# A change to a kernel

A Trainium2 kernel in Tile. Each change is traced through the code before it is run; then its result is given, and at the end why.

## The inputs

From the reference program:

~~~python
D_MODEL = 1024
BATCH = 1
SEQ = 512
DEPTH = 2
GRID_W = 64
ROPE_THETA = 10000.0
EPS = 1e-6
Q_BLOCK = 128
MLA_HEADS = 8
MLA_Q_LORA = 256
MLA_KV_LORA = 128
MLA_NOPE = 64
MLA_ROPE = 32
MLA_V = 64
MLA_QK = MLA_NOPE + MLA_ROPE
GQA_HEADS = 8
GQA_KV_HEADS = 2
GQA_HEAD_DIM = 64
POOL_WINDOWS = (2, 4, 8, 16)
POOL_GROUPS = 4
POOL_GROUP = 128
POOL_WIDTH = POOL_GROUPS * POOL_GROUP
N_BRANCH = 3
MLA_OUT = MLA_HEADS * MLA_V
GQA_OUT = GQA_HEADS * GQA_HEAD_DIM
D_FF = 2816
CONV_W = 3
IN_SIZES = (MLA_Q_LORA, MLA_KV_LORA, MLA_ROPE,
            GQA_HEADS * GQA_HEAD_DIM, GQA_KV_HEADS * GQA_HEAD_DIM, GQA_KV_HEADS * GQA_HEAD_DIM,
            POOL_WIDTH, N_BRANCH * D_MODEL)
IN_WIDTH = (MLA_Q_LORA + MLA_KV_LORA + MLA_ROPE
            + (GQA_HEADS + 2 * GQA_KV_HEADS) * GQA_HEAD_DIM
            + POOL_WIDTH + N_BRANCH * D_MODEL)
kernel_name = 'hybrid_mla_gqa_pool_convffn_encoder'
_drawn_inputs = setup_inputs
def setup_inputs(seed: int = 0) -> dict:
    key = jax.random.key(seed)
    ks = jax.random.split(key, 24)
    f32 = jnp.float32
    def dense(k, shape, fan_in):
        return jax.random.normal(k, shape, f32) * (fan_in ** -0.5)
    def gain(k, shape):
        return 1.0 + 0.1 * jax.random.normal(k, shape, f32)
    L = DEPTH
    conv_center = jnp.zeros((CONV_W, 1), f32).at[CONV_W // 2].set(1.0)
    return {
        'x': jax.random.normal(ks[0], (BATCH, SEQ, D_MODEL), f32),
        'attn_norm_g': gain(ks[1], (L, D_MODEL)),
        'w_in': dense(ks[2], (L, D_MODEL, IN_WIDTH), D_MODEL),
        'mla_q_norm_g': gain(ks[3], (L, MLA_Q_LORA)),
        'mla_w_uq': dense(ks[4], (L, MLA_Q_LORA, MLA_HEADS * MLA_QK), MLA_Q_LORA),
        'mla_kv_norm_g': gain(ks[5], (L, MLA_KV_LORA)),
        'mla_w_ukv': dense(ks[6], (L, MLA_KV_LORA, MLA_HEADS * (MLA_NOPE + MLA_V)), MLA_KV_LORA),
        'mla_q_head_g': gain(ks[7], (L, MLA_QK)),
        'mla_k_head_g': gain(ks[8], (L, MLA_QK)),
        'gqa_q_head_g': gain(ks[9], (L, GQA_HEAD_DIM)),
        'gqa_k_head_g': gain(ks[10], (L, GQA_HEAD_DIM)),
        'pool_w': dense(ks[11], (L, POOL_GROUPS, POOL_GROUP, POOL_GROUP), POOL_GROUP),
        'pool_scale': gain(ks[12], (L, POOL_WIDTH)),
        'w_branch_mla': dense(ks[13], (L, MLA_OUT, D_MODEL), MLA_OUT),
        'w_branch_gqa': dense(ks[14], (L, GQA_OUT, D_MODEL), GQA_OUT),
        'w_branch_pool': dense(ks[15], (L, POOL_WIDTH, D_MODEL), POOL_WIDTH),
        'w_out': dense(ks[16], (L, D_MODEL, D_MODEL), D_MODEL),
        'ffn_norm_g': gain(ks[17], (L, D_MODEL)),
        'ffn_w_up': dense(ks[18], (L, D_MODEL, 2 * D_FF), D_MODEL),
        'ffn_conv_w': conv_center[None] + 0.3 * jax.random.normal(ks[19], (L, CONV_W, 2 * D_FF), f32),
        'ffn_conv_b': 0.01 * jax.random.normal(ks[20], (L, 2 * D_FF), f32),
        'ffn_w_down': dense(ks[21], (L, D_FF, D_MODEL), D_FF),
    }
def setup_inputs(seed=0):
    import zlib
    import numpy as np
    out = dict(_drawn_inputs(seed))
    spreads = {}
    factors = {'mla_q_norm_g': 7.654,
     'mla_kv_norm_g': 4.207,
     'mla_q_head_g': 6.963,
     'mla_k_head_g': 6.554,
     'gqa_q_head_g': 8.0,
     'gqa_k_head_g': 8.0,
     'ffn_conv_b': 5.543}
    for name, (base, spread) in spreads.items():
        noise = np.random.default_rng([zlib.crc32(name.encode()), seed]).standard_normal(out[name].shape)
        drawn = base * np.exp(spread * noise) if base else spread * noise
        out[name] = __import__('jax').numpy.asarray(drawn.astype(out[name].dtype))
    for name, factor in factors.items():
        out[name] = (out[name] * factor).astype(out[name].dtype)
    return out
~~~

## The kernel

This version passes the check below. Parts that the changes do not touch are left out, as marked.

~~~python
import heapq
from contextlib import ExitStack
import numpy as np
import concourse.bass as bass
import concourse.tile as tile
from concourse import mybir
from concourse._compat import with_exitstack
F32 = mybir.dt.float32
F32R = mybir.dt.float32r
I32 = mybir.dt.int32
AF = mybir.ActivationFunctionType
ALU = mybir.AluOpType
AX = mybir.AxisListType
PSUM = bass.MemoryType.PSUM
P = 128
T = 512
D = 1024
KC = D // P
L = 2
EPS = 1e-6
GRID_W = 64
D_FF = 2816
FC = D_FF // P
WINDOWS = (2, 4, 8, 16)
SLOT = 512
NSLOT = 47
WIDE = 528
NWIDE = 5
RAW = 3
EXTRA = (("q", 2, (2, 5)), ("n", 2, (6, 7)), ("v", 1, (2, 5)))
# ... lines 31 to 36 stand in the diff
END = object()
RSQRT_BITS = 1597463007.0
SLACK = 35
# ... lines 40 to 45 stand in the diff
PRM_AG, PRM_FG, PRM_PS, PRM_CQ, PRM_CKV = 0, 8, 16, 20, 22
PRM_W0 = 23
PRM_W1 = PRM_W0 + 2 * FC
PRM_W2 = PRM_W1 + 2 * FC
PRM_B = PRM_W2 + 2 * FC
PRM_MQ = PRM_B + 2 * FC
NPRM = PRM_MQ + 2
C_ID, C_CG, C_SG, C_CM, C_SM, C_EDGE, C_GRP, C_SEL = 0, 128, 384, 640, 768, 896, 960, 1088
NCST = C_SEL + 16
def _order(br):
    r, lag = [], LAG[br]
    for m in range(KC + lag):
        r += [(k, pos.index(m)) for k, b, pos in EXTRA if b == br and m in pos]
        if m < KC:
            r.append(("g", m))
        if m >= lag:
            r.append(("b", m - lag))
    return r
# ... lines 64 to 70 stand in the diff
    return r + [T] * (2 * KC) + [T] * (4 * FC) + [T] * (2 * FC)
def _stream():
    pieces, slots = [], []
    for wd in _widths() * L:
        if len(slots) <= KC or slots[-1] + wd > 1024:
            slots.append(0)
        pieces.append((len(slots) - 1, slots[-1], wd))
        slots[-1] += wd
    return pieces, slots
class Filler:
    def __init__(self, gen, total):
        self.gen, self.total, self.done = gen, total, 0
    def step(self):
        if self.done < self.total:
            next(self.gen)
            self.done += 1
            return True
        return False
    def upto(self, target):
        while self.done < min(self.total, round(target)):
            self.step()
    def finish(self):
        self.upto(self.total)
        for _ in self.gen:
            raise AssertionError("more units than said")
class Clock:
    SEM = 0.15
    def __init__(self):
        self.now, self.n, self.heap, self.busy = 0.0, 0, [], False
        self.fin, self.free, self.ready = 0.0, {}, {}
        self.source = self.last = None
    def at(self, dt, fn):
        heapq.heappush(self.heap, (self.now + dt, self.n, fn))
        self.n += 1
    def took(self, engine, cost):
        start = self.now + (0.0 if self.source is None else 0.13 if self.source == engine else self.SEM)
        self.free[engine] = max(start, self.free.get(engine, 0.0)) + cost
        self.last = engine
        self.fin = max(self.fin, self.free[engine])
    def pop(self):
        t, _, fn = heapq.heappop(self.heap)
        keep, self.now = self.now, t
# ... lines 113 to 116 left out
        self.now = keep
    def to(self, t):
        if self.busy:
            return
        while self.heap and self.heap[0][0] <= max(t, self.now):
            self.pop()
        self.now = max(t, self.now)
    def done(self, *key):
        self.ready[key] = self.fin + self.SEM
    def need(self, *keys):
        for k in keys:
            while k not in self.ready:
                self.pop()
            self.to(self.ready[k])
    def has(self, *keys):
        return all(self.ready.get(k, 1e9) <= self.now for k in keys)
    def chain(self, *steps, after=0.2):
        def go(n, source=None):
            if n == len(steps):
                return
            keys, fn = steps[n] if isinstance(steps[n], tuple) else ((), steps[n])
            late = [self.ready.get(k, self.now + 0.5) for k in keys]
            if late and max(late) > self.now:
                self.at(max(late) - self.now, lambda: go(n))
                return
            self.fin, self.source, self.last = self.now, source, None
            fn()
            source, self.source = self.last, None
            self.at(max(0.0, self.fin - self.now), lambda: go(n + 1, source))
        self.at(after, lambda: go(0))
# ... lines 147 to 149 left out
class Engine:
    TABLE = {AF.Exp: 2, AF.Tanh: 2, AF.Silu: 3}
    def __init__(self, ck, eng, kind):
        self.ck, self.eng, self.kind, self.table = ck, eng, kind, 0
    def _count(self, ap, per, fixed):
# ... lines 155 to 157 left out
        self.ck.took(self.kind, fixed + per * n)
    def activation(self, out, in_, func, **k):
        t = self.TABLE.get(func)
        if t and t != self.table and not (t == 2 and func is AF.Tanh and self.table == 3):
            self.table = t
            self.ck.took(self.kind, 1.28)
        self._count(out, 0.00084, 0.09 + 0.09 * (len(k) > 0))
        return self.eng.activation(out, in_, func, **k)
# ... lines 166 to 176 left out
    def tensor_scalar(self, out, *a):
        self._count(out, *((0.0043, 0.2) if self.kind == "Pool" else (0.00055, 0.07)))
        return self.eng.tensor_scalar(out, *a)
# ... lines 180 to 185 left out
    def transpose(self, out, in_):
        self._two(out)
        return self.eng.transpose(out, in_)
# ... lines 189 to 192 left out
def trunk(ctx: ExitStack, tc: tile.TileContext, x, w, prm, gb, cst, out):
    nc = tc.nc
    ctx.enter_context(tc.manual_schedule())
    ck = Clock()
    at, need, done, chain = ck.at, ck.need, ck.done, ck.chain
    V, A, G = Engine(ck, nc.vector, "DVE"), Engine(ck, nc.scalar, "ACT"), Engine(ck, nc.gpsimd, "Pool")
# ... lines 199 to 221 left out
    def ps(tag):
        while not banks[tag]:
            ck.pop()
        ck.to(heapq.heappop(banks[tag]))
# ... lines 226 to 228 left out
    def soonest(*tags):
        for t in tags:
            while not banks[t]:
                ck.pop()
        return min(tags, key=lambda t: banks[t][0])
    def free(tag):
        heapq.heappush(banks[tag], ck.fin + ck.SEM)
# ... lines 236 to 241 left out
    def w_dma():
        i = st["dma"]
        t = slot("raw") if i < KC else rawp.tile([P, 1024], F32, tag="raw", name=f"raw{i}")
# ... lines 245 to 247 left out
    def w_split():
# ... lines 249 to 253 left out
        ck.fin = ck.now
        if j == 0:
            V.tensor_copy(hi[:, :wd], r)
        else:
            A.activation(hi[:, :wd], r, AF.Copy)
        e = V if j < KC + 3 else pick(W_BIAS, ck.fin + ck.SEM)
        ck.free[e.kind] = max(ck.free.get(e.kind, 0.0), ck.fin + ck.SEM)
# ... lines 261 to 264 left out
    def pick(bias, t=0.0):
        t = max(t, ck.now)
        dve, pool = (max(t, ck.free.get(e, 0.0)) for e in ("DVE", "Pool"))
# ... lines 268 to 283 left out
    def mm(o, lhsT, rhs, start, stop):
        PE.matmul(o, lhsT=lhsT, rhs=rhs, start=start, stop=stop)
        ck.to(ck.now + max(0.107, rhs.shape[-1] / 2370.0))
    def turn(o, src):
        PE.transpose(o, src, ident)
        ck.to(ck.now + 0.107)
# ... lines 290 to 293 left out
    XM = cp.tile([P, KC, T], F32, tag="XM", name="XM")
    HH = cp.tile([P, KC, T], F32R, tag="HH", name="HH")
    HL = cp.tile([P, KC, T], F32R, tag="HL", name="HL")
    unit = cp.tile([P, P], F32R, tag="unit", name="unit")
    C = cp.tile([P, NCST], F32, tag="C", name="C")
    xsp = dp.tile([KC, P, T], F32, tag="xsp", name="xsp")
# ... lines 300 to 304 left out
    for l in range(L):
        t = cp.tile([P, NPRM], F32, tag=f"prm{l}", name=f"prm{l}")
        prms.append(t)
    def split(hi, lo, src, scale=None, eng=None):
        steps = []
        if scale is None:
            steps.append(lambda: A.activation(hi, src, AF.Copy))
            steps.append(lambda: (eng or V).tensor_tensor(lo, src, f(hi), ALU.subtract))
        else:
            steps.append(lambda: A.activation(hi, src, AF.Copy, scale=scale))
            steps.append(lambda: V.scalar_tensor_tensor(lo, src, scale, f(hi), ALU.mult, ALU.subtract))
        return steps
    def norm_steps(gen, kc, g, sq):
# ... lines 318 to 320 left out
        def hi():
            A.activation(hh, xk, AF.Copy, scale=g)
            if sq is not None:
                A.activation(t[:, :T], xk, AF.Square)
        def lo():
            V.scalar_tensor_tensor(hl, xk, g, f(hh), ALU.mult, ALU.subtract)
            done("H", gen, kc)
        def add():
            if kc > 0:
                G.tensor_tensor(sq[:, :T], sq[:, :T], t[:, :T], ALU.add)
            done("sq", gen, kc)
        return [hi, lo, add]
    def rsqrt_steps(a, n, key, eng=None):
        if n == 8:
            return [lambda: G.tensor_tensor(a, a, bc(mhalf, [P, 8]), ALU.pow), lambda: done(*key)]
        y = small("y0", [P, 32])[:, :n]
        t = small("yt", [P, 32])[:, :n]
        def newton(to):
            if eng:
                eng.tensor_tensor(t, y, a, ALU.mult)
                eng.tensor_tensor(t, t, y, ALU.mult)
                eng.tensor_scalar(t, t, -0.5, 1.5, ALU.mult, ALU.add)
                eng.tensor_tensor(to, t, y, ALU.mult)
                return
            V.tensor_tensor(t, y, a, ALU.mult)
            V.scalar_tensor_tensor(t, t, -0.5, y, ALU.mult, ALU.mult)
            V.scalar_tensor_tensor(to, t, 1.5, y, ALU.add, ALU.mult)
        def guess():
            V.tensor_scalar(y.bitcast(I32), a.bitcast(I32), -0.5, RSQRT_BITS, ALU.mult, ALU.add)
        def go():
            guess()
            for to in (y, y, a):
                newton(to)
        if eng:
            return [guess, *[lambda to=to: newton(to) for to in (y, y, a)], lambda: done(*key)]
        return [go, lambda: done(*key)]
    def norm_begin(gen, sq):
        t, part = slot("sqT"), small("prt", [P, 16])
        parts[gen] = part
        chain(([("sq", gen, kc) for kc in range(KC)], lambda: V.transpose(t[:, :T], sq[:, :T])),
# ... lines 361 to 367 stand in the diff
        mm(s2[:, :16], C[:, C_GRP:C_GRP + P], parts.pop(gen), True, True)
        a, a4 = small("fac", [P, 16]), small("fac4", [P, 16])
        rt, rbc = out["rt"], out["rbc"] = small("rt", [P, 4]), slot("rbc")
        def mean():
            V.tensor_scalar(a, s2[:, :16], 1.0 / D, EPS, ALU.mult, ALU.add)
            free("S")
        def tokens():
            V.tensor_tensor(a4, a, C[:, C_SEL:C_SEL + 16], ALU.mult)
            V.tensor_reduce(rt, a4.rearrange("p (b g) -> p b g", g=4), AX.X, ALU.add)
            done("rt", gen)
        def rows():
            V.transpose(rbc[:, :T].rearrange("p (j r) -> p j r", r=32), bc(a.unsqueeze(2), [P, 16, 32]))
            done("rbc", gen)
        chain(mean, lambda: G.tensor_tensor(a, a, bc(mhalf, [P, 16]), ALU.pow), tokens, rows, after=0.3)
    def copy(out, in_, psum=True, bias=C_BIAS):
        n = 1
        for d in out.shape[1:]:
            n *= d
        act = max(ck.now, ck.free.get("ACT", 0.0)) + 0.09 + 0.00084 * n
        dve = max(ck.now, ck.free.get("DVE", 0.0)) + 0.07 + (0.00105 if psum else 0.00053) * n
        if dve + bias < act:
            V.tensor_copy(out, in_, psum)
        else:
            A.activation(out, in_, AF.Copy)
    parts = {}
    def bc(ap, shape):
        return ap.to_broadcast(shape)
    def rope_steps(dst, src, cs, sn, shape, half, eng2, eng=None):
        hold = []
        def parts():
# ... lines 398 to 403 left out
            hold.append(t2v)
# ... lines 405 to 413 left out
        return [parts, add]
    def layer(l, sq, xsrc):
        pr = prms[l]
        G1, G2 = 2 * l, 2 * l + 1
# ... lines 418 to 423 left out
        gcol = small("gcol", [P, 1], bufs=1)
        def tables():
            V.tensor_tensor(gcol[0:96], pr[0:96, PRM_MQ:PRM_MQ + 1], pr[0:96, PRM_MQ + 1:PRM_MQ + 2], ALU.mult)
            V.tensor_scalar(gcol[0:64], gcol[0:64], 96.0 ** -0.5, None, ALU.mult)
            V.tensor_scalar(gt[:, 0:128], gt[:, 0:128], 64.0 ** -0.5, None, ALU.mult)
            V.tensor_scalar(gt[:, 256:384], gt[:, 256:384], 96.0 ** -0.5, None, ALU.mult)
            for tb, o in zip(tabs, (0, 128)):
                for i, c0 in ((0, C_CG), (1, C_SG)):
                    G.tensor_tensor(
                        tb[:, 256 * i:256 * i + 256].rearrange("p (b f) -> p b f", b=4),
                        C[:, c0:c0 + 256].rearrange("p (b f) -> p b f", b=4),
                        bc(gt[:, None, o + 64 * i:o + 64 * i + 64], [P, 4, 64]), ALU.mult)
            for n, (o, c0) in enumerate(((256 + 64, C_CM), (352, C_SM), (384 + 64, C_CM), (480, C_SM))):
                G.tensor_tensor(
                    tabm[:, 128 * n:128 * n + 128].rearrange("p (b f) -> p b f", b=4),
                    C[:, c0:c0 + 128].rearrange("p (b f) -> p b f", b=4),
                    bc(gt[:, None, o:o + 32], [P, 4, 32]), ALU.mult)
        if l:
            at(8.0, tables)
        else:
# ... lines 444 to 450 stand in the diff
                if st["use"] == 1:
                    for n, (x_, w_) in enumerate(((HH, wh), (HL, wh), (HH, wl))):
                        for b in range(4):
                            mm(banks[b][:, :wd], x_[:, kc, b * P:b * P + P], w_[:, :wd], n == 0, False)
                    continue
                for b in range(4):
                    bs = slice(b * P, b * P + P)
                    mm3(banks[b][:, :wd], HH[:, kc, bs], HL[:, kc, bs], wh[:, :wd], wl[:, :wd],
                        kc == 0, kc == KC - 1)
        def feat_major(acc, gen):
            for kc in range(KC):
                if kc:
                    yield
                if kc % 4 == 0:
                    wh, wl = wnext()
                need(("H", gen, kc))
                ws = slice((kc % 4) * P, (kc % 4) * P + P)
                mm3(acc, wh[:, ws], wl[:, ws], HH[:, kc, :], HL[:, kc, :], kc == 0, kc == KC - 1)
        def run(gen):
            for _ in gen:
                pass
        nrm = {}
        ltags = ("acc", "acc", "ST", "ST")
        latb = [ps(t) for t in ltags]
        norm_begin(G1, sq)
        tok_major(latb, 384)
        def rtok(b):
            return nrm["rt"][:, b:b + 1]
        mx = [slot("mx") for _ in range(4)]
        ssc = small("ssc", [P, 4, 2])
        ssr = small("ssr", [P, 40])
        def lat_evac(b):
            A.activation(mx[b][:, :384], latb[b][:, :384], AF.Copy, scale=rtok(b))
            free(ltags[b])
            j = slot("junk")
            A.activation(j[:, 0:256], mx[b][:, 0:256], AF.Square, accum_out=ssc[:, b, 0:1])
            A.activation(j[:, 256:384], mx[b][:, 256:384], AF.Square, accum_out=ssc[:, b, 1:2])
# ... lines 488 to 501 stand in the diff
            p = wide("pp")
            wins, tail = [], []
            rng = {16: {2: (1, 527), 4: (2, 526), 8: (4, 524), 16: (8, 520)},
                   8: {2: (5, 523), 4: (6, 522), 8: (8, 520)},
                   4: {2: (7, 521), 4: (8, 520)}, 2: {2: (8, 520)}}[WINDOWS[g]]
            def evac():
                V.memset(p[:, 0:8], 0.0)
                V.memset(p[:, 520:528], 0.0)
                V.tensor_tensor(p[:, 8:520], acc, nrm["rbc"][:, :T], ALU.mult)
                free(tag)
                wins.append(p)
            def window(step):
                c0, c1 = rng[step]
                nx = wide("win")
                q = step // 4
                i0, i1 = ((c0 - 1, c1 - 1), (c0, c1)) if step == 2 else ((c0 - q, c1 - q), (c0 + q, c1 + q))
                (G if g >= 2 else V).tensor_tensor(nx[:, c0:c1], wins[-1][:, i0[0]:i0[1]], wins[-1][:, i1[0]:i1[1]],
                                                   ALU.add)
                wins.append(nx)
            def mix():
                cur, e0 = wins[-1], C_EDGE + 16 * g
                V.tensor_tensor(cur[:, 8:16], cur[:, 8:16], C[:, e0:e0 + 8], ALU.mult)
                V.tensor_tensor(cur[:, 512:520], cur[:, 512:520], C[:, e0 + 8:e0 + 16], ALU.mult)
                V.scalar_tensor_tensor(cur[:, 8:520], cur[:, 8:520], 1.0 / WINDOWS[g], p[:, 8:520],
                                       ALU.mult, ALU.subtract)
                mh, ml = slot("mxh", F32R), slot("mxl", F32R)
                m = cur[:, 8:520]
                mixed[g] = (mh, ml)
                tail.extend(split(mh[:, :T], ml[:, :T], m) + [lambda: done("mix", l, g)])
                chain(*tail, after=ck.fin - ck.now)
            st_ = [([("rbc", G1)], evac)]
            step = 2
            while step <= WINDOWS[g]:
                st_.append(lambda step=step: window(step))
                step *= 2
            return st_ + [mix]
        ptags = ("AV", "AV", "mi", "S")
# ... lines 539 to 545 stand in the diff
            d = dp.tile([4, P, 384], F32, tag=f"dl{l}", name=f"dl{l}")
            trs, tos = [], []
            def turn_block(b):
                trs.append(slot("tr"))
                V.transpose(trs[b][:, :384], mx[b][:, :384])
            def put(b):
                SY.dma_start(d[b], trs[b][:, :384])
                ck.fin = ck.now + (D_OUT if b == 3 else 0.1)
            def get(j):
                to = slot("tf")
                src = d.rearrange("b (i f) (c t) -> c f (b i) t", i=4, t=32)
                for c in range(4):
                    SY.dma_start(to[32 * c:32 * c + 32, :T].rearrange("f (g t) -> f g t", t=32), src[4 * j + c])
                chain(*split(lat[j][0][:, :T], lat[j][1][:, :T], to[:, :T], col(PRM_CQ + j)),
                      lambda: done("latT", l, j), after=D_LAT)
# ... lines 561 to 569 stand in the diff
        vg0 = small("vg0", [P, 4, 2])
        for b in range(4):
            v = slot("vg", F32R)
            VG.append((v[:, 0:256].rearrange("p (h f) -> p h f", f=P), vg0[:, b]))
        for j in range(2):
            KAB.append((slot("ka", F32R), slot("kb", F32R)))
        def set_ones():
            for vh, _ in VG:
                V.memset(f(vh[:, :, 64:65]), 1.0)
            for _, kb in KAB:
                V.memset(f(kb[64:65, :T]), 1.0)
        at(14.0, set_ones)
        tok_major(gqb, T)
        gqo = [slot("gqr") for _ in range(4)]
        def gq_square(b):
            j = slot("gqs")
            A.activation(j[:, :T], gqb[b], AF.Square, scale=rtok(b))
            def sums():
                V.tensor_reduce(ssr[:, 8 * b:8 * b + 8], j[:, :T].rearrange("p (h f) -> p h f", f=64),
                                AX.X, ALU.add)
                done("gqs", l, b)
            chain(sums, after=ck.fin - ck.now + 0.1)
        def gq_rope(b):
# ... lines 593 to 595 left out
            parts, add = rope_steps(o, q, cs, sn, [P, 8, 64], 32, V, G)
            parts()
            free(qtags[b])
            chain(add, lambda: done("gqr", l, b), after=ck.fin - ck.now)
        def gq_mean():
            V.scalar_tensor_tensor(ssr[:, 0:32], ssr[:, 0:32], 1.0 / 64, bc(eps, [P, 32]), ALU.mult, ALU.add)
        def gq_token():
            s_ = ssr[:, 0:32].rearrange("p (b h) -> p b h", b=4)
            V.tensor_tensor(s_, s_, bc(nrm["rt"].unsqueeze(2), [P, 4, 8]), ALU.mult)
# ... lines 605 to 610 left out
        chain(([("gqs", l, b) for b in range(4)], gq_mean), *rsqrt_steps(ssr[:, 0:32], 32, ("ssr", l)), gq_token,
# ... lines 612 to 629 left out
        def gk_evac():
            for b in range(4):
                A.activation(gkn[:, b * P:b * P + P], kvb[b][:, 0:P], AF.Copy, scale=rtok(b))
            chain(*rope_steps(heads(gk1), heads(gkn), *(
                bc(tabs[1][:, o:o + 256].rearrange("p (b f) -> p b f", b=4)[:, :, None, :], [P, 4, 2, 64])
                for o in (0, 256)), [P, 4, 2, 64], 32, V), lambda: done("gkr", l), after=ck.fin - ck.now)
        def heads(t):
            return t[:, :T].rearrange("p (b h f) -> p b h f", b=4, h=2)
        def gk_square():
            A.activation(kj[:, :T], gkn[:, :T], AF.Square)
# ... lines 640 to 646 left out
        def kv_evac(b):
            vh, v0 = VG[b]
            src = kvb[b][:, P:2 * P].rearrange("p (h f) -> p h f", f=64)
            A.activation(vh[:, :, 0:64], src, AF.Copy, scale=rtok(b))
            A.activation(krt[:, b, :], kvb[b][:, 2 * P:288], AF.Copy, scale=rtok(b))
# ... lines 652 to 657 left out
            chain(lo, after=ck.fin - ck.now + 0.1)
        chain(gk_evac, gk_square, gk_sum, *rsqrt_steps(ssr[:, 32:40], 8, ("ssk", l)), ([("gkr", l)], gk_norm))
        chain(*[lambda b=b: kv_evac(b) for b in range(4)], after=2.0)
        def gk_turn():
# ... lines 662 to 664 left out
            def hi():
                for j in range(2):
                    ka, kb = KAB[j]
                    js = slice(64 * j, 64 * j + 64)
                    A.activation(ka[0:64, :T], kT[js], AF.Copy)
# ... lines 670 to 679 left out
        def gates(br, okey, odst, mode):
            hold = {}
            def gate(m):
                tag = "AV" if br == 2 and m < 2 else "acc"
                acc = ps(tag)
                yield from feat_major(acc, G1)
                t = hold[m] = slot("gt")
                def logits():
                    V.tensor_tensor(t[:, :T], acc, nrm["rbc"][:, :T], ALU.mult)
                    free(tag)
                chain(([("rbc", G1)], logits), lambda: A.activation(t[:, :T], t[:, :T], AF.Tanh, scale=0.5))
            def branch(m):
# ... lines 692 to 695 left out
                        yield
                    need((okey, l, kc))
                    ws = slice(kc * P, kc * P + P)
                    oh, ol = odst[kc]
                    mm3(acc, wh[:, ws], wl[:, ws], oh[:, :T], ol[:, :T], kc == 0, kc == 3)
                t = hold.pop(m)
                def product():
                    dst = XM[:, m, :] if mode == "first" else t[:, :T]
                    V.scalar_tensor_tensor(dst, t[:, :T], 1.0, acc, ALU.add, ALU.mult)
                    free("acc")
                def add():
                    (V if mode == "last" else G).tensor_tensor(XM[:, m, :], XM[:, m, :], t[:, :T], ALU.add)
                def fin():
                    SY.dma_start(XM[:, m, :], xsrc[m])
                    done("mrg", l, m)
                if mode == "first":
                    chain(product)
                elif mode == "add":
                    chain(product, add)
                else:
# ... lines 716 to 730 stand in the diff
                    tick += 1
                    more = next(work, END) is not END
                    yield
        mla_make = {}
        VM = {}
        vm0 = small("vm0", [P, 4, 8])
        ss = small("ssm", [P, 2, 2, 4, 4])
        krr = small("krr", [P, 4, 32], bufs=1)
        kj_ = small("kj", [P, 4, 32], bufs=1)
        kss = small("kss", [P, 4], bufs=1)
        def rotary():
            G.tensor_tensor(kj_, krt, krt, ALU.mult)
        def make_q(g):
            ws = (wnext(), wnext())
            for b in range(4):
                if b:
                    yield
                bs = slice(b * P, b * P + P)
                acc = ps("acc")
                for kc, (wh, wl) in enumerate(ws):
                    need(("latT", l, kc))
                    lh, ll = lat[kc]
                    mm3(acc[:, :384], lh[:, bs], ll[:, bs], wh[:, :384], wl[:, :384], kc == 0, kc == 1)
                q_out(g, b, acc)
            if g == 1:
                chain(([("ssq", l, i, b) for i in range(2) for b in range(4)],
                       lambda: G.tensor_scalar(ss[:, 0], ss[:, 0], 1.0 / 96, EPS, ALU.mult, ALU.add)),
                      *rsqrt_steps(ss[:, 0].rearrange("p g b c -> p (g b c)"), 32, ("ssmq", l), G),
                      *[z for i in range(2) for z in q_norm(i)])
        def q_out(g, b, acc):
# ... lines 761 to 767 left out
            chain(copies, lambda: A.activation(j[:, :384], MQ[g][:, b].rearrange("p h f -> p (h f)"), AF.Square), sums)
        def q_norm(g):
# ... lines 770 to 773 left out
            def scale(p):
# ... lines 775 to 779 left out
            return [lambda: scale(0), lambda: scale(1), lambda: part(0, 16), lambda: part(16, 0),
                    lambda: G.tensor_tensor(qr, qr, bc(cs, [P, 4, 4, 32]), ALU.mult),
                    lambda: G.tensor_tensor(qr, qr, r2, ALU.add), lambda: done("mq", l, g)]
        def make_n(g):
            wh, wl = wnext()
            need(("latT", l, 2))
            lh, ll = lat[2]
# ... lines 787 to 794 left out
            lat.append((slot("cph", F32R), slot("cpl", F32R)))
            def by_keys():
                for o, src in zip(lat[3], lat[2]):
                    A.activation(o[:, :T].rearrange("p (i b t) -> p i b t", i=4, b=4),
                                 f(src[:, :T]).rearrange("p (b i t) -> p i b t", i=4, b=4), AF.Copy)
# ... lines 800 to 805 left out
            chain(([("krr", l), *[("ssn", l, i, p) for i in range(2) for p in range(2)]], sums),
                  *rsqrt_steps(ss[:, 1].rearrange("p g b c -> p (g b c)"), 32, ("ssm", l), G),
# ... lines 808 to 812 left out
        def n_out(g, p, acc):
# ... lines 814 to 821 left out
            chain(copies, lambda: A.activation(j[:, :T].rearrange("p (b h f) -> p b h f", b=2, h=4),
# ... lines 823 to 833 left out
        def make_v(g):
            wh, wl = wnext()
            need(("latp", l))
            lh, ll = lat[3]
# ... lines 838 to 843 left out
        def v_out(g, p, acc):
            vs = []
            for i in range(2):
# ... lines 847 to 852 left out
                vs.append((vh, v0, acc[:, 256 * i:256 * i + 256].rearrange("p (h f) -> p h f", f=64)))
# ... lines 854 to 865 left out
        mla_make.update(q=make_q, n=make_n, v=make_v)
        turned = {}
        def block_turn(what, h, srcs, n):
# ... lines 869 to 875 left out
            def put():
                SY.dma_start(d, tr[:, :P * n])
                ck.fin = ck.now + D_OUT
            def get():
                for j in range(n):
                    SY.dma_start(to[32 * j:32 * j + 32, :T].rearrange("f (i c) -> f i c", i=4),
                                 d.rearrange("(i f) (j c) -> j f i c", i=4, j=n)[j])
                ck.fin = ck.now + D_IN
                done(what, l, h)
            return turn_blocks, put, get
# ... lines 886 to 889 left out
        def attention(kind, fill, okey, odst):
# ... lines 891 to 895 left out
            def t_q(h):
# ... lines 897 to 905 left out
                chain(lambda: A.activation(qf[0:96, :T], qf[0:96, :T], AF.Copy, scale=gcol[0:96]),
                      lambda: A.activation(qa[0:96, :T], qf[0:96, :T], AF.Copy), lo, after=0.0)
            def t_pair(h):
# ... lines 909 to 917 left out
                steps = []
                for i in range(2):
# ... lines 920 to 923 left out
                    def hi(qa=qa, own=own):
                        A.activation(qa[own, :T], tp[own], AF.Copy)
                    def lo(i=i, qa=qa, qb=qb, own=own, other=other):
# ... lines 927 to 929 left out
                        A.activation(qb[0:64, :T], qa[own, :T], AF.Copy)
                        done(*key("q", h + i))
                    steps.append((hi, lo))
                chain(steps[0][0], steps[1][0], steps[0][1], steps[1][1])
# ... lines 934 to 941 left out
            def t_k(h):
# ... lines 943 to 948 left out
                def hi():
                    G.memset(f(ka[96:97, :T]), 1.0)
                    A.activation(ka[0:96, :T], kf[0:96, :T], AF.Copy)
# ... lines 952 to 956 left out
            def s_max(h, b):
# ... lines 958 to 968 left out
                def row():
                    nc.scalar.dma_start(f((s["qb"][64:65] if gqa else s["qa"][96:97])[:, :T]), f(s["nm"]))
                    ck.fin = ck.now + D_ROW
                    done(*key("m", h))
                chain(red, *[row] * (b == 3))
            def probs(h, k):
# ... lines 975 to 990 left out
                def ex():
                    A.activation(sc, sc, AF.Exp)
# ... lines 993 to 998 left out
                def rest():
                    if k == 0:
                        s["t"] = slot("vt", F32R)
                        A.activation(s["t"][:, :T], sc, AF.Copy, scale=vals(h, k)[1])
# ... lines 1003 to 1033 left out
            def o_out(h):
# ... lines 1035 to 1039 left out
                def in_order(o, src):
# ... lines 1041 to 1043 left out
                    A.activation(o, src, AF.Copy)
# ... lines 1045 to 1052 left out
                steps = [copies]
                if h % 2 == 1:
# ... lines 1055 to 1057 left out
                    steps += [lambda: V.transpose(turned[:, :T], sums[:, :T]),
                              lambda: V.reciprocal(inv, turned[:, :T].rearrange("p (b f) -> p b f", f=32)[:, :, 0])]
                    steps += [add, lambda: (A.activation(inv[32:64], inv[0:32], AF.Copy),
                                            A.activation(inv[96:128], inv[64:96], AF.Copy))]
                    steps += [lambda: V.transpose(sums[:, :T].rearrange("p (b f) -> p b f", f=32),
                                                  bc(inv.unsqueeze(2), [P, 16, 32]))]
                    steps += [lambda: (V if h == 7 else G).tensor_tensor(raw[:, :T], raw[:, :T], sums[:, :T], ALU.mult),
                              *split(oh[:, :T], ol[:, :T], raw[:, :T], eng=V if h == 7 else G),
                              lambda: done(okey, l, h // 2)]
                chain(*steps)
            plan = []
            tt, tq, tk, s0, ds, ah, al, end = PLAN[kind]
            for h in range(8):
                p0 = 4.0 * (h - 1)
                plan += [(p0 + tq, t_q, (h,)), (p0 + tk, t_k, (h,))]
                if h > gqa:
                    plan.append((p0 + tt, go_turn, (h,)))
# ... lines 1075 to 1077 left out
                plan.append((p0 + 7 + al + REST, av_rest, (h,)))
# ... lines 1079 to 1097 left out
            def waiting(fn, *args):
                keys, tag = waits(fn, *args)
                tags = (tag,) if isinstance(tag, str) else tag or ()
                return not ck.has(*keys) or bool(tags) and not any(banks[t] and banks[t][0] <= ck.now for t in tags)
            f0, first = fill.done, plan[0][0]
            for pos, fn, args in plan:
                target = f0 + (fill.total - f0) * min(1.0, (stretch(pos) - stretch(first)) / (end - stretch(first)))
# ... lines 1105 to 1110 left out
        def units(br):
            return sum(UNITS[k] for k, _ in _order(br))
        rest = {br: Filler(gates(br, *a), units(br)) for br, a in ((1, ("og", ogqa, "add")), (0, ("om", omla, "last")))}
        def beside(now, br):
            yield from now
            for _ in range(SOONER[br]):
                rest[br].step()
# ... lines 1118 to 1122 left out
        fa = Filler(beside(gates(2, "op", opool, "first"), 1), units(2) + SOONER[1])
        fa.upto(PRE_A)
        while not ck.has(("gkn", l)) and fa.step():
# ... lines 1126 to 1131 left out
        while not ck.has(*[("gqn", l, b) for b in range(4)]) and fa.step():
# ... lines 1133 to 1138 left out
        while not ck.has(("tq", l, 0)) and fb.step():
# ... lines 1140 to 1144 left out
        for m in range(KC):
            tag = tags[m % 3]
            acc = ps(tag)
            for kc in range(KC):
# ... lines 1149 to 1152 left out
                mm3(acc, wh[:, ws], wl[:, ws], merged[kc][0][:, :T], merged[kc][1][:, :T], kc == 0, kc == KC - 1)
# ... lines 1154 to 1160 left out
        def up_evac(c, part, acc, tag):
            ci = c + part * FC
            u, a = slot("u"), slot("a")
            def scale():
                V.tensor_tensor(u[:, :T], acc, fin["rbc"][:, :T], ALU.mult)
                free(tag)
            steps = [
                ([("rbc", G2)], scale),
                lambda: A.activation(a[:, :T], u[:, :T], AF.Identity, bias=col(PRM_B + ci),
                                     scale=col(PRM_W1 + ci)),
# ... lines 1171 to 1174 left out
            if part == 0:
                def gate():
                    A.activation(a[:, :T], a[:, :T], AF.Silu)
                    gated[c] = a
                    done("gate", l, c)
                steps.append(gate)
            else:
# ... lines 1182 to 1185 left out
                steps += [([("gate", l, c)], prod), *split(ah[:, :T], al[:, :T], a[:, :T], eng=G),
                          lambda: done("act", l, c)]
            chain(*steps)
        n = 0
        norm_begin(G2, sq)
        for c in range(FC):
            for part in range(2):
# ... lines 1193 to 1195 left out
                for i, _ in enumerate(feat_major(acc, G2)):
                    norm_finish(G2, fin, n == 3 and i == 6)
# ... lines 1198 to 1205 left out
        def out_half(n):
            ts = slice(256 * n, 256 * n + 256)
            V.tensor_tensor(XM[:, KC - 1, ts], two[n][:, :256], XM[:, KC - 1, ts], ALU.add)
            (SY, nc.scalar)[n].dma_start(out[KC - 1][:, ts], XM[:, KC - 1, ts])
        for m in range(KC):
            tag = tags[m % 3]
            acc = ps(tag)
            for kc in range(FC):
# ... lines 1214 to 1218 left out
                if not (last and m == KC - 1):
# ... lines 1220 to 1223 left out
                else:
                    half(0, kc, wh[:, ws], wl[:, ws])
                    tail.append((kc, wh[:, ws], wl[:, ws]))
# ... lines 1227 to 1236 left out
            steps = [resid]
            if not last:
                steps += norm_steps(G2 + 1, m, prms[l + 1][:, PRM_AG + m:PRM_AG + m + 1], sq)
            chain(*steps)
# ... lines 1241 to 1247 left out
    A.activation(warm, warm, AF.Exp)
# ... lines 1249 to 1256 left out
    for kc in range(KC):
# ... lines 1258 to 1263 left out
    for j in range(KC):
        at(3.7 + 1.85 * (j > 0) + 1.5 * max(0, j - 1), lambda j=j: w_ahead(j))
    def square(kc, t):
        A.activation(t[:, :T], XM[:, kc, :], AF.Square)
# ... lines 1268 to 1272 left out
    sqt = [sq] + [slot("sqt") for _ in range(1, KC)]
    for kc in range(KC):
        chain(*norm_steps(0, kc, prms[0][:, PRM_AG + kc:PRM_AG + kc + 1], None)[:2], after=3.4 + 1.27 * kc)
        at(9.0 + 1.27 * kc, lambda kc=kc: square(kc, sqt[kc]))
    chain(*[([("sqt", kc)], lambda kc=kc: sum_up(kc, sqt[kc])) for kc in range(KC)], after=11.0)
    ck.to(4.3)
    for l in range(L):
        sq = layer(l, sq, x if l == 0 else xsp)
    ck.drain()
    assert st["use"] == len(pieces), st
def _blocks(wm, kcs):
    n = wm.shape[1]
    return wm.reshape(kcs, P, n).transpose(1, 0, 2).reshape(P, kcs * n)
def _cut(a):
    return [a[:, c:c + T] for c in range(0, a.shape[1], T)]
def _pack_weights(i):
    res = []
    for l in range(L):
        cq, ckv, kr, gq, gk, gv, pool, gate = np.split(
            i["w_in"][l], np.cumsum([256, 128, 32, 512, 128, 128, 512]), axis=1)
        def rows(*parts):
            wm = np.concatenate(parts, axis=1)
            return [wm[kc * P:kc * P + P] for kc in range(KC)]
        res += rows(cq, ckv)
        for g in range(4):
# ... lines 1298 to 1304 stand in the diff
            for k, m in _order(br):
                c = slice(m * P, m * P + P)
                if k == "g":
                    res += _cut(_blocks(gate[:, br * D:(br + 1) * D][:, c], KC))
                elif k == "b":
                    res += _cut(_blocks(wb[br][:, c], 4))
                elif k == "q":
                    res += [uq[kc * P:kc * P + P, m * 384:m * 384 + 384] for kc in range(2)]
                else:
                    c = slice(0, 64) if k == "n" else slice(64, P)
                    res.append(ukv[:, 4 * m:4 * m + 4, c].reshape(P, 256))
        for m in range(KC):
            res += _cut(_blocks(i["w_out"][l][:, m * P:m * P + P], KC))
        up = i["ffn_w_up"][l]
        for c in range(FC):
            for o in (0, D_FF):
                res += _cut(_blocks(up[:, o + c * P:o + c * P + P], KC))
        dn = i["ffn_w_down"][l]
        res += _cut(np.concatenate([_blocks(dn[:, m * P:m * P + P], FC) for m in range(KC)], axis=1))
    pieces, swidth = _stream()
    assert [a.shape[1] for a in res] == [wd for _, _, wd in pieces]
    slots = [[] for _ in swidth]
    for (sl, _, _), a in zip(pieces, res):
        slots[sl].append(a)
    return np.concatenate([np.concatenate(a, axis=1).reshape(-1) for a in slots])
def _pack_params(i):
    def cols(v):
        return v.reshape(L, -1, P).transpose(0, 2, 1)
    def ones_after(v):
        return np.concatenate([v[:, :64], np.ones((L, 64), np.float32)], axis=1)
    cw = i["ffn_conv_w"]
    prm = np.concatenate([cols(i["attn_norm_g"]), cols(i["ffn_norm_g"]), cols(i["pool_scale"]),
                          cols(i["mla_q_norm_g"]), cols(i["mla_kv_norm_g"]),
                          cols(cw[:, 0]), cols(cw[:, 1]), cols(cw[:, 2]), cols(i["ffn_conv_b"]),
                          cols(ones_after(i["mla_q_head_g"])), cols(ones_after(i["mla_k_head_g"]))], axis=2)
# ... lines 1340 to 1345 left out
def _tables(rot):
# ... lines 1347 to 1352 left out
    def tok(a):
        return a.astype(np.float32).reshape(4, P, rot).transpose(1, 0, 2).reshape(P, 4 * rot)
# ... lines 1355 to 1369 left out
def kernel(**inputs):
# ... lines 1371 to 1374 left out
    arrays = {
        "x": np.ascontiguousarray(i["x"][0].T).reshape(KC, P, T),
# ... lines 1377 to 1384 left out
    aps["out"] = nc.dram_tensor("out", (KC, P, T), F32, kind="ExternalOutput").ap()
# ... lines 1386 to 1389 left out
    return np.ascontiguousarray(y.reshape(D, T).T)[None]
~~~

## The check

Each version is built for the chip and then run in the instruction-level simulator with its race detector on. The run must end, and the outputs must be finite and agree with the reference within bounds. A version can fail by a data race, a semaphore race, a deadlock, NaN or inf, wrong values, a read of memory that it has not written, or a refusal by the build. The simulator fills memory that was never written with NaN and refuses most reads of bytes that still belong to an earlier tile. Tile gives a tile its slot at its first write; tiles of one tag take their slots in the order in which the code first writes them, while other ready work may be reordered; a deadlock over slots is found when the kernel is built.

## Change 1, to the kernel above

~~~diff
--- before.py
+++ after.py
@@ -31,6 +31,7 @@
 SOONER = {1: 3 * KC, 0: 6 * KC}
 LAG = {2: 1, 1: 4, 0: 8}
 PRO = 0.47
+MID = 5
 PRE_A = 16
 PRE_B = 8
 LA = 3
@@ -40,6 +41,7 @@
 PLAN = {"gqa": (-4.2, -1.0, -0.2, 0.0, 0.65, 2.411, 4.57, 32.003),
         "mla": (-6.2, -2.9, -1.0, 0.1, 0.64, 1.678, 1.82, 35.5)}
 D_ROW, D_OUT, D_IN, D_LAT = 3.4, 3.2, 4.0, 6.0
+D_SUM = 2.0
 REST = 0.4
 W_BIAS = 2.54
 C_BIAS = 0.2
@@ -64,7 +66,7 @@
 WIDTHS = {"g": [T, T], "b": [T], "q": [384, 384], "n": [256], "v": [256]}
 UNITS = {"g": KC, "b": 4, "q": 4, "n": 2, "v": 2}
 def _widths():
-    r = [384] * KC + [T] * 8 + [T] * KC + [288] * 4 + [T] + [288] * 4
+    r = [384] * KC + [T] * 8 + [T] * KC + [288] * MID + [T] + [288] * (KC - MID)
     for br in (2, 1, 0):
         for k, _ in _order(br):
             r += WIDTHS[k]
@@ -361,7 +363,7 @@
               lambda: V.tensor_reduce(part, t[:, :T].rearrange("p (j r) -> p j r", r=32), AX.X, ALU.add),
               lambda: done("prt", gen), after=0.0)
     def norm_finish(gen, out, force=False):
-        if gen not in parts or not (force or ck.has(("prt", gen))):
+        if gen not in parts or not (force or ck.ready.get(("prt", gen), 1e9) + D_SUM <= ck.now):
             return
         need(("prt", gen))
         s2 = ps("S")
@@ -444,7 +446,7 @@
             chain(([("rt", G1)], tables), after=20.0)
         def tok_major(banks, wd, between=None):
             for kc in range(KC):
-                if between and kc == 4:
+                if between and kc == MID:
                     between()
                 wh, wl = wnext()
                 need(("H", G1, kc))
@@ -488,14 +490,14 @@
         def lat_mean():
             for c0, n in ((0, 256), (1, 128)):
                 V.tensor_scalar(ssc[:, :, c0:c0 + 1], ssc[:, :, c0:c0 + 1], 1.0 / n, EPS, ALU.mult, ALU.add)
-        def lat_norm():
-            for b in range(4):
-                V.tensor_scalar(mx[b][:, 0:256], mx[b][:, 0:256], ssc[:, b, 0:1], None, ALU.mult)
-                V.tensor_scalar(mx[b][:, 256:384], mx[b][:, 256:384], ssc[:, b, 1:2], None, ALU.mult)
-            done("lat", l)
+        def lat_norm(b):
+            A.activation(mx[b][:, 0:256], mx[b][:, 0:256], AF.Copy, scale=ssc[:, b, 0:1])
+            A.activation(mx[b][:, 256:384], mx[b][:, 256:384], AF.Copy, scale=ssc[:, b, 1:2])
+            done("lat", l, b)
         def latents():
             chain(*[([("rt", G1)], lambda b=b: lat_evac(b)) for b in range(4)], lat_mean,
-                  *rsqrt_steps(ssc.rearrange("p a b -> p (a b)"), 8, ("ssc", l)), lat_norm)
+                  *rsqrt_steps(ssc.rearrange("p a b -> p (a b)"), 8, ("ssc", l)),
+                  *[lambda b=b: lat_norm(b) for b in range(4)])
         latents()
         mixed = {}
         def pool_steps(g, acc, tag):
@@ -539,7 +541,7 @@
         for g in range(4):
             acc = ps(ptags[g])
             for n, _ in enumerate(feat_major(acc, G1)):
-                norm_finish(G1, nrm, g == 1 and n == 6)
+                norm_finish(G1, nrm, g == 1 and n == 7)
             chain(*pool_steps(g, acc, ptags[g]))
         lat = [(slot("cth", F32R), slot("ctl", F32R)) for _ in range(3)]
         def lat_turn():
@@ -561,9 +563,9 @@
                 ck.fin = ck.now + 1.5
             steps = []
             for b in range(4):
-                steps += [lambda b=b: turn_block(b), lambda b=b: put(b)]
+                steps += [([("lat", l, b)], lambda b=b: turn_block(b)), lambda b=b: put(b)]
             chain(*steps, *[lambda j=j: get(j) for j in (2, 0, 1)], after=0.1)
-        chain(([("lat", l)], lat_turn))
+        chain(([("lat", l, 0)], lat_turn))
         qtags = ("AV", "AV", "mi", "ST")
         gqb = [ps(t) for t in qtags]
         VG, KAB = [], []
@@ -716,15 +718,16 @@
                     mh, ml = slot("mgh", F32R), slot("mgl", F32R)
                     merged[m] = (mh, ml)
                     chain(product, add, *split(mh[:, :T], ml[:, :T], XM[:, m, :]), fin)
-            extra, tick, gap = None, 0, 2
+            extra, tick, when = None, 0, None
             for k, m in _order(br):
                 if k in mla_make:
-                    extra, tick, gap = mla_make[k](m), 0, 2 if k == "q" else 4
+                    extra, tick, when = mla_make[k](m), 0, k
                     continue
                 work = branch(m) if k == "b" else gate(m)
-                more = True
+                more, first = True, tick
                 while more:
-                    if extra and tick % gap == 0:
+                    n = tick - first
+                    if extra and (tick % 2 == 0 if when == "q" else k == "g" and n in ((2, 6) if when == "n" else (3,))):
                         if next(extra, END) is END:
                             extra = None
                         yield
@@ -1298,7 +1301,7 @@
             res += _cut(_blocks(pool[:, g * P:g * P + P], KC))
         res += rows(gq)
         res += rows(gk, gv, kr)
-        res.insert(len(res) - 4, i["pool_w"][l].transpose(1, 0, 2).reshape(P, T))
+        res.insert(len(res) - KC + MID, i["pool_w"][l].transpose(1, 0, 2).reshape(P, T))
         uq, ukv = i["mla_w_uq"][l], i["mla_w_ukv"][l].reshape(P, 8, P)
         wb = (i["w_branch_mla"][l], i["w_branch_gqa"][l], i["w_branch_pool"][l])
         for br in (2, 1, 0):
~~~

### Trace

1. The hunks in order.
- `MID = 5` and `D_SUM = 2.0` are new constants.
- `_widths` puts the 512-wide pool piece after 5 of the eight 288-wide pieces, not 4.
- `norm_finish` polls for `prt` plus 2.0 on the planning clock; it touches PSUM tag "S".
- `tok_major` calls `between` at kc == MID.
- `lat_norm` is per block on ScalarE, with keys ("lat", l, b), on `mx` and `ssc`.
- The forced `norm_finish` moves from n == 6 to n == 7.
- `lat_turn` waits per block.
- The `gates` loop changes when `extra` (make_q, make_n, make_v) is advanced, which touches the weight stream and tag "acc".
- `res.insert` moves to `len(res) - KC + MID`.

2. Stream order around MID. `_widths` gives 288 x 5, 512, 288 x 3. On the host, the last eight entries of `res` are the gk/gv/kr rows, and inserting at len - 3 leaves five before it. The kernel runs `between` at kc == 5, before that trip's `wnext()`, so five 288 pieces are consumed first. `_stream` packs 864 | 576 | 800 | 576, then the 512 pairs. Both the packer and the kernel use `_stream()`, so offsets agree. The three sites match.

3. Does the forced call still happen? `feat_major` yields only `if kc:`, so kc = 1..7 gives seven yields and n = 0..6. Thus `g == 1 and n == 7` is never true, and the force is dead. The call then depends on `ck.ready.get(("prt", gen)) + D_SUM <= ck.now`. In layer 0, squares are queued at 9.0 + 1.27*kc, the last near 17.9, so the sums end near 19 to 20 and `prt` a little later. The first `tok_major` runs 96 matmuls of 384 columns, 0.162 each, about 15.5 in all from 4.3, paced by H. Pool groups add 24 * 0.216 = 5.2 each. The poll therefore should succeed in group 0 or 1, before group 3 takes "S". In layer 1 the sums come early against the same 15.5. The lost force is a weakness, but these estimates do not make it a failure; the elided cost lines prevent an exact time.

4. Latents. `A.activation(mx[b][:, 0:256], ..., AF.Copy, scale=ssc[:, b, 0:1])` takes a [128,1] pointer scale in SBUF, which the Trainium skill's ScalarE page allows. `ssc` is written by lat_evac, lat_mean and the pow step, all earlier in the same chain. Each `done("lat", l, b)` follows both writes of block b, and `turn_block(b)` waits on that key. The chain wrapper retries while a key is missing. The old key ("lat", l) has no printed waiter left. `mx` is read by V.transpose after the ScalarE write; Tile orders that pair by its dependency tracking. Nothing is lost here.

5. The gates loop for "q". `_order(2)` has lag 1: m = 2 yields ("q",0), ("g",2), ("b",1). At "q", `extra = make_q(0)`, tick = 0, when = "q". In the next work item tick % 2 == 0 holds on the first trip, so `next(extra)` runs before `next(work)`. make_q's `ws = (wnext(), wnext())` takes its two 384-wide pieces ahead of the gate. Its four units fall at ticks 0, 2, 4, 6. This agrees with `WIDTHS` and with the host order.

6. The same loop for "n". `_order(2)` at m = 6 yields ("n",0), ("g",6), ("b",5). The stream therefore holds widths 256, then 512, 512 for the gate, then 512 for the branch. The host packs the same: for "n" it appends a `reshape(P, 256)` array before the gate's `_cut`.
In the kernel, "n" sets `extra = make_n(0)`, tick 0, when "n", and continues. Then work = gate(6), first = 0.
- Trip n = 0: the condition is `k == "g" and n in (2, 6)`, which is false. `next(work)` enters gate, and `feat_major` at kc = 0 executes `wh, wl = wnext()`.
- Trip n = 1: kc = 1.
- Trip n = 2: `next(extra)` enters make_n, whose first statement is `wh, wl = wnext()`.

7. Could make_n have taken its piece at creation? The loop uses `next(extra, END)`, and UNITS gives "n" two units, so make_n must be an iterator. Its unit yields stand in elided lines 787 to 794. Written like make_q, a plain generator function runs nothing until its first `next`. The printed body begins with `wnext()` directly, with no inner function before it. In the old loop tick % gap == 0 at tick 0 made the first `next(extra)` come before the gate, which is what the packing requires. So the take order has swapped.

8. Consequence. `wnext()` has no argument that names a piece. Gate 6 at kc = 0 gets the 256-wide "n" piece. It was split by `V.tensor_copy(hi[:, :wd], r)` or `A.activation(hi[:, :wd], r, AF.Copy)` with wd = 256, so only columns 0..255 are filled. `ws = slice((kc % 4) * P, ...)` reads columns 0:128 at kc 0 and 128:256 at kc 1, which are written but wrong. At kc 2 it reads 256:384 and at kc 3 384:512, which this piece's split never writes. Those bytes are unwritten by this tile and belong to an earlier occupant of a ring slot, or were never written. If `wnext` returned a narrowed view, the slice would be out of bounds instead. The elided `wnext` body decides only between those forms.

9. The unit counts. Gate 6 takes eight trips, n = 0..7; extra runs at 2 and 6, two units, as UNITS says. Gate 7 is alike. For "v" in branch 1, m = 2 and gate 3 give one unit each at n = 3, again two. So Filler totals hold and no StopIteration masks the fault. The "v" piece is swapped in the same way in branch 1, later.

10. Weighing. The pieces around MID and the latent chain hold. The dead force is only a possible fault. The swapped piece is fixed by Python order on every schedule, and its unwritten columns are first read in layer 0, branch 2, gate 6, kc 2. Wrong products from kc 0 and 1 would be seen only at the output, after the refused read. The forecast is a read of weight columns that the current tile never had written.

Verdict before the run: it reads memory that it has not written, or goes out of bounds (chance of passing: 4 in 100).

### Result

The version read memory that it had not written, or went out of bounds.

~~~text
RuntimeError: Attempt to read data for sbuf tensor wh54_1600 (id: 313) accessed memory that's potentially conflicting with
  - wh48_1394 (line 254, id: 274)
~~~

## Trying a fix

Steps 6 to 8 found it: wh54 is piece 54, the 256-wide "n" piece that gate 6 takes at kc 0, and the refused bytes are left from wh48. `_widths` and `_pack_weights` must place "n" and "v" between the two pieces of their gate.

~~~diff
--- before.py
+++ after.py
@@ -69,6 +69,11 @@
     r = [384] * KC + [T] * 8 + [T] * KC + [288] * MID + [T] + [288] * (KC - MID)
     for br in (2, 1, 0):
+        late = []
         for k, _ in _order(br):
-            r += WIDTHS[k]
+            if k in ("n", "v"):
+                late = WIDTHS[k]
+                continue
+            r += WIDTHS[k][:1] + late + WIDTHS[k][1:]
+            late = []
     return r + [T] * (2 * KC) + [T] * (4 * FC) + [T] * (2 * FC)
 def _stream():
@@ -1306,8 +1311,11 @@
         wb = (i["w_branch_mla"][l], i["w_branch_gqa"][l], i["w_branch_pool"][l])
         for br in (2, 1, 0):
+            late = []
             for k, m in _order(br):
                 c = slice(m * P, m * P + P)
                 if k == "g":
-                    res += _cut(_blocks(gate[:, br * D:(br + 1) * D][:, c], KC))
+                    halves = _cut(_blocks(gate[:, br * D:(br + 1) * D][:, c], KC))
+                    res += halves[:1] + late + halves[1:]
+                    late = []
                 elif k == "b":
                     res += _cut(_blocks(wb[br][:, c], 4))
@@ -1316,5 +1324,5 @@
                 else:
                     c = slice(0, 64) if k == "n" else slice(64, P)
-                    res.append(ukv[:, 4 * m:4 * m + 4, c].reshape(P, 256))
+                    late = [ukv[:, 4 * m:4 * m + 4, c].reshape(P, 256)]
         for m in range(KC):
             res += _cut(_blocks(i["w_out"][l][:, m * P:m * P + P], KC))
~~~

A gate takes its pieces on trips 0 and 4; "n" enters on trip 2 and "v" on trip 3, before `next(work)`, so both fall between them, as the patched stream now says. The "n" piece stays in use past one later `wnext()` and the "v" piece past two, while "q" already spans more. The left-out body of `wnext`, the new slot packing and the force that never fires at n == 7 remain as risks, none of them strong. Chance of passing: 86 in 100.

The patched version passed the check.

The pass confirms that stream order and take order now agree, and the later entry of "n" and "v" stays. It cures the fault without added waits, gives up nothing of the change, and was not run on a chip. "The "v" piece past two" holds for ("v", 0); ("v", 1) spans gate 5's second piece, branch 1's piece and gate 6's first. That is three, as many as for the first "q" piece, which spans the second "q" piece and gate 2's or gate 5's two pieces.

## Why change 1 failed

The deciding rule is in the kernel's code: `wnext()` names no piece, so the order of the calls must equal the packed order. Before the change, `tick % gap == 0` was true at tick 0 and kept the two alike. On a chip the harm would be real: gate 6 would multiply by the wrong weights (not run).

The trace in hindsight. Steps 6 to 8 decided it, and they hold.

Step 7 rested on left-out lines 787 to 794 for `make_n` being a generator, and step 8 left the body of `wnext` open; the message names a conflict with an older tile, which is step 8's first form.

Step 3's dead force at `n == 7` also stands in the patched version, so it did no harm in that simulation. Step 9's "v" swap follows from the same printed condition, and the same `late` removes it. That step places both units in gates 2 and 3, which fits ("v", 0); for ("v", 1) they fall in gates 5 and 6, with branch 1 between them.

To carry over. When a change moves the moment at which interleaved generators first run, list the order in which they call an unnamed stream reader such as `wnext()` and compare it, piece by piece with widths, to the packed order.
